# A change to a kernel

A Trainium2 kernel in Tile. Each change is traced through the code before it is run; then its result is given, and at the end why.

## The inputs

From the reference program:

~~~python
D_MODEL = 1024
BATCH = 1
SEQ = 512
DEPTH = 2
N_MIXERS = 2
PLE_DIM = 256
D_FF = 4 * D_MODEL
EPS = 1e-6
HG_KDIM = 128
HG_HEADS = D_MODEL // HG_KDIM
HG_VDIM = D_MODEL // HG_HEADS
HG_QK = HG_HEADS * HG_KDIM
HG_V = HG_HEADS * HG_VDIM
HG_CHUNK = 64
N_HGRN = (DEPTH + 1) // 2
MLA_HEADS = 16
MLA_Q_RANK = 384
MLA_KV_RANK = 256
MLA_NOPE = 128
MLA_ROPE = 64
MLA_V = 128
ROPE_BASE = 10000.0
Q_BLOCK = 128
N_MLA = DEPTH // 2
DEPTH_2 = 1
N_MEM = 256
MIX_WIDTH = D_MODEL
DA_WIDTH = MIX_WIDTH // 2
CV_WIDTH = MIX_WIDTH - DA_WIDTH
DA_HEADS = 4
DA_VDIM = DA_WIDTH // DA_HEADS
DA_QKDIM = DA_VDIM // 2
ROT_DIM = DA_QKDIM // 4
ROPE_THETA = 500000.0
CV_KERNEL = 31
X_HEADS = 4
X_HEAD_DIM = D_MODEL // X_HEADS
D_FF_2 = 2816
FFN_KERNEL = 3
Q_COLS = DA_HEADS * 2 * DA_QKDIM
K_COLS = DA_HEADS * 2 * DA_QKDIM
V_COLS = DA_HEADS * DA_VDIM
CV_COLS = 2 * CV_WIDTH
IN_COLS = Q_COLS + K_COLS + V_COLS + CV_COLS
_drawn_inputs = setup_inputs
def setup_inputs(seed=0):
    out = dict(first_inputs(seed))
    for name, value in second_inputs(seed + 1).items():
        if name != "x":
            out[name + "_2"] = value
    return out
def setup_inputs(seed=0):
    import zlib
    import numpy as np
    out = dict(_drawn_inputs(seed))
    spreads = {}
    factors = {'mla_q_norm': 7.23,
     'norm_mix_g_2': 8.0,
     'lam_q1_2': 8.0,
     'lam_k1_2': 8.0,
     'lam_q2_2': 8.0,
     'lam_k2_2': 8.0,
     'subln_g_2': 8.0,
     'cv_dw_b_2': 8.0,
     'cv_ln_g_2': 8.0,
     'cv_ln_b_2': 8.0,
     'norm_cross_g_2': 8.0,
     'norm_mem_g_2': 8.0,
     'norm_ffn_g_2': 8.0,
     'norm_final_g_2': 2.857}
    for name, (base, spread) in spreads.items():
        noise = np.random.default_rng([zlib.crc32(name.encode()), seed]).standard_normal(out[name].shape)
        drawn = base * np.exp(spread * noise) if base else spread * noise
        out[name] = __import__('jax').numpy.asarray(drawn.astype(out[name].dtype))
    for name, factor in factors.items():
        out[name] = (out[name] * factor).astype(out[name].dtype)
    return out
~~~

## The kernel

This version passes the check below. Parts that the changes do not touch are left out, as marked.

~~~python
from contextlib import ExitStack
import numpy as np
import concourse.bass as bass
import concourse.tile as tile
from concourse import mybir
from concourse._compat import with_exitstack
from concourse.masks import make_identity
F32 = mybir.dt.float32
F32R = mybir.dt.float32r
I32 = mybir.dt.int32
U8 = mybir.dt.uint8
AF = mybir.ActivationFunctionType
ALU = mybir.AluOpType
AX = mybir.AxisListType
MUL, ADD, SUB, MAX = ALU.mult, ALU.add, ALU.subtract, ALU.max
P = 128
S = 512
D = 1024
KT = D // P
NT = S // P
EPS = 1e-6
HALF = [slice(0, 256), slice(256, 512)]
FULL = slice(0, 512)
# ... lines 24 to 34 left out
def kernel_body(ctx: ExitStack, tc: tile.TileContext, I: dict, out: bass.AP, stop=None, dump=None):
    nc = tc.nc
    PSUM = bass.MemoryType.PSUM
    def pool(st, name, bufs=1, **kw):
        return st.enter_context(tc.tile_pool(name=name, bufs=bufs, **kw))
    const = pool(ctx, "const")
    wraw = pool(ctx, "wraw", 2)
    wsp = pool(ctx, "wsp", 6)
# ... lines 43 to 45 left out
    small = pool(ctx, "small", 4)
    banks = {}
    bank_st = [None]
    def psum_plan(**plan):
        if bank_st[0] is not None:
            bank_st[0].close()
        bank_st[0] = ExitStack()
        banks.clear()
        for name, bufs in plan.items():
            banks[name] = bank_st[0].enter_context(
                tc.tile_pool(name="ps_" + name, bufs=bufs, space=PSUM, reuse_waits="tile"))
    ctx.callback(lambda: bank_st[0].close())
    psum_plan(mm=6, st=2)
    def phase():
        st = ExitStack()
        return st
    def ppool(st, name, bufs=1, **kw):
        return st.enter_context(tc.tile_pool(name=name, bufs=bufs, reuse_waits="tile", **kw))
    act, dve, pe, dma = nc.scalar, nc.vector, nc.tensor, nc.sync
    def r32(ap):
        return ap.bitcast(F32)
    def bank(name="mm"):
        return banks[name].tile([P, 512], F32, tag=name, name=name)
    def sbank():
        return bank("st")
    def T(dtype=F32):
        return tmp.tile([P, 512], dtype, tag="t", name="t")
    def xtile(dtype=F32R):
        return xp.tile([P, 512], dtype, tag="x", name="x")
    ident = const.tile([P, P], F32, name="ident")
    make_identity(nc, ident)
    ones = const.tile([P, 2], F32, name="ones")
# ... lines 78 to 83 left out
        raw = const.tile([P, P], F32, tag="graw", name="graw", bufs=2)
# ... lines 85 to 88 left out
        ps = sbank()
# ... lines 90 to 101 left out
    def gcol(name, i):
        return gains[name][:, i:i + 1]
    def rsqrt_col(ms_ps, n, inv_d, tag="y"):
        ms = small.tile([P, n], F32, tag="ms", name="ms")
        dve.tensor_scalar(ms, ms_ps, inv_d, EPS, op0=MUL, op1=ADD)
        yi = small.tile([P, n], I32, tag="yi", name="yi")
        dve.tensor_scalar(yi, ms.bitcast(I32), -0.5, 0x5F1FFFF9, op0=MUL, op1=ADD)
        y = yi.bitcast(F32)
        for it, (c0, c1) in enumerate(RSQRT_STEPS):
            a = small.tile([P, n], F32, tag="nr_a", name="nr_a")
            dve.scalar_tensor_tensor(a, ms, c1, y, op0=MUL, op1=MUL)
            b = small.tile([P, n], F32, tag="nr_b", name="nr_b")
            dve.tensor_tensor(b, a, y, op=MUL)
            y2 = small.tile([P, n], F32, tag=tag if it else "nr_y", name="nr_y")
            dve.scalar_tensor_tensor(y2, b, c0, y, op0=ADD, op1=MUL)
            y = y2
        return y
# ... lines 119 to 122 left out
    def bcast(ps, c0, y, nt, y0=0):
        for i in range(nt):
            pe.matmul(ps[:, c0 + i * P:c0 + (i + 1) * P], lhsT=y[:, y0 + i:y0 + i + 1].to_broadcast([P, P]),
                      rhs=ident, start=True, stop=True)
    def sqacc(acc, src, first, sl, src_sl=None):
        s = src[:, sl if src_sl is None else src_sl]
        if first:
            act.activation(acc[:, sl], s, AF.Square)
        else:
            sq = T()
            act.activation(sq[:, sl], s, AF.Square)
            dve.tensor_tensor(acc[:, sl], acc[:, sl], sq[:, sl], op=ADD)
    def rstd_of(acc, sl, inv_d, tag="y"):
        t0, nt = sl.start // P, (sl.stop - sl.start) // P
        ps = sbank()
        col_sums(ps, 0, acc, t0, nt)
        return rsqrt_col(ps[:, :nt], nt, inv_d, tag)
    def wload(src, eng=None):
        raw = wraw.tile([P, 2048], F32, tag="raw", name="raw")
        shp = src.shape
        n = 1
        for s in shp[1:]:
            n *= s
        v = raw[:, :n]
        if len(shp) == 3:
            v = v.rearrange("p (a b) -> p a b", a=shp[1])
        elif len(shp) == 4:
            v = v.rearrange("p (a b c) -> p a b c", a=shp[1], b=shp[2])
        (eng or dma).dma_start(out=v, in_=src)
        return v
    def wsplit(src):
        a, b = src.shape[1], src.shape[2]
        hi = wsp.tile([P, 1024], F32R, tag="hi", name="hi")
        lo = wsp.tile([P, 1024], F32R, tag="lo", name="lo")
# ... lines 157 to 159 left out
        dve.tensor_tensor(lv, src, r32(hv), op=SUB)
# ... lines 161 to 163 left out
    def col_units(w, c0, ncols, cw=128):
        v = wview(w)
        kt = v.shape[1]
        per = 2048 // kt
        res = []
        for c in range(c0, c0 + ncols, per):
            n = min(per, c0 + ncols - c)
            raw = wload(v[:, :, c:c + n])
            for u in range(0, n, 1024 // kt):
                un = min(1024 // kt, n - u)
                res.append(wsplit(raw[:, :, u:u + un]))
        return res
    def mm3(ps, a, b, start, stop):
        m = pe.matmul(ps, lhsT=a[0], rhs=b[0], start=start, stop=False)
        pe.matmul(ps, lhsT=a[0], rhs=b[1], start=False, stop=False)
        pe.matmul(ps, lhsT=a[1], rhs=b[0], start=False, stop=stop)
        return m
    def ws(u, k, c=slice(0, 128)):
        return u[0][:, k, c], u[1][:, k, c]
    def xs(x, k, sl=FULL):
        return x[0][k][:, sl], x[1][k][:, sl]
    def split_act(dst, src, sl=FULL, scale=None):
        hi, lo = dst
        if scale is None:
            act.copy(hi[:, sl], src)
            dve.tensor_tensor(lo[:, sl], src, r32(hi[:, sl]), op=SUB)
        else:
            act.activation(hi[:, sl], src, AF.Copy, scale=scale)
            dve.scalar_tensor_tensor(lo[:, sl], src, scale, r32(hi[:, sl]), op0=MUL, op1=SUB)
# ... lines 193 to 202 left out
    def vtile(tag):
        return vec.tile([P, S], F32, tag=tag, name=tag, bufs=1 if tag == "bc" else 2)
    def done(tag, src, tiles=KT):
        if stop == tag:
            for i in range(tiles):
                dma.dma_start(out=out[i], in_=src[i])
            return True
        return False
    def bc_sbuf(acc, inv_d, dst, sl=FULL, scale=None):
        y = rstd_of(acc, sl, inv_d)
        nt = (sl.stop - sl.start) // P
        ps = sbank()
# ... lines 215 to 220 left out
        ps = sbank()
# ... lines 222 to 236 left out
            raw = wraw.tile([P, 2048], F32, tag="raw", name="raw")
# ... lines 238 to 243 left out
    with ExitStack() as st:
        xin = ppool(st, "xin", 4)
        xt = [xin.tile([P, D], F32, tag="xin", name="xin") for _ in range(NT)]
# ... lines 247 to 262 left out
        for t in range(NT):
            sq = xin.tile([P, D], F32, tag="sqx", name="sqx", bufs=1)
            act.activation(sq, xt[t], AF.Square, accum_out=ms0[:, t:t + 1])
        rs = rsqrt_col(ms0, NT, 1.0 / D)
    st = phase()
# ... lines 268 to 312 left out
    psum_plan(go=1, gu=2, ga=2, st=1, mm=2)
    def hg_v(pr):
        raw = wload(wview(hgw)[:, :, 3072 + pr * 256:3072 + (pr + 1) * 256])
# ... lines 316 to 328 left out
    def hg_proj(hd):
        us = hg_u.pop(hd) if hd in hg_u else hg_units(hd)
        res = []
# ... lines 332 to 356 left out
    def gla(hd):
# ... lines 358 to 431 left out
        sq = T()
# ... lines 433 to 436 left out
        ps = sbank()
        bcast(ps, 0, y, NT)
        yt = xtile(F32)
        dve.tensor_tensor(yt, og, ps, op=MUL)
# ... lines 441 to 460 left out
    xy = new_x()
# ... lines 462 to 464 left out
    psum_plan(mm=6, st=2)
    def sq_tile(sl):
        return T()
    def proj_post(w, x, gpost, i0, gpre, j0, mt, evac, pre):
        acc = vtile("acc")
        units = col_units(w, 0, 512)
        pss = [bank() for _ in range(4)]
# ... lines 472 to 477 left out
        units = col_units(w, 512, 512)
        acc2 = vtile("acc") if gpre is not None else None
        xn = None
        for sl in HALF:
# ... lines 482 to 487 left out
            if xn is None:
                xn = new_x()
# ... lines 490 to 493 left out
    def by_halves(units, x, n):
        pss = [bank() for _ in range(n)]
# ... lines 496 to 503 left out
    def mlp(i, x, acc_in, first_units, pre, mid=None):
        w1, w2 = I["w_mlp_in"][i], I["w_mlp_out"][i]
        w2v = wview(w2)
        with ExitStack() as st:
# ... lines 508 to 512 left out
            def make_u(c, n, ps):
# ... lines 514 to 517 left out
                hi, lo = xtile(), xtile()
# ... lines 519 to 522 left out
            def w1_step(c):
                units = first_units if c == 0 else col_units(w1, c * 512, 512)
                if c == 0:
                    pss = by_halves(units, x, 4)
# ... lines 527 to 535 left out
            def w2_units(c):
                res = []
# ... lines 538 to 541 left out
            def w2_step(c):
                units = w2_units(c)
# ... lines 544 to 560 left out
            units = w2_units(7)
            u = us.pop(7)
            acc = vtile("acc")
            xn = None
            for sl in HALF:
# ... lines 566 to 572 left out
                if xn is None:
                    xn = new_x()
# ... lines 575 to 581 left out
            acc = vtile("acc")
            acc2 = vtile("acc")
            def gate(n, ps, sl, first):
# ... lines 585 to 587 left out
                sqacc(acc, m[n], first, sl)
            pss = by_halves(units_g, xn, 4)
            for n in range(4):
                gate(n, pss[n], FULL, n == 0)
            units = col_units(wg, 512, 512)
            x2 = None
            for sl in HALF:
                for n in range(4):
                    ps = bank()
                    for k in range(KT):
                        mm3(ps[:, 0:256], ws(units[n], k), xs(xn, k, sl), k == 0, k == KT - 1)
# ... lines 599 to 605 left out
    def ple_e(i, ep):
        wp = wview(I["w_ple_proj"][i])
        pin = wraw.tile([P, 2048], F32, tag="raw", name="raw")
        pv = pin[:, :1024].rearrange("p (t d) -> p t d", t=NT)
        dma.dma_start(out=pv, in_=I["p"][i, 0].rearrange("(t p) d -> p t d", p=P))
        px = ([], [])
        for k in range(2):
            ps = sbank()
            for t in range(NT):
                pe.transpose(ps[:, t * P:(t + 1) * P], pv[:, t, k * P:(k + 1) * P], ident)
            a, b = T(F32R), T(F32R)
            split_act((a, b), ps)
            px[0].append(a)
            px[1].append(b)
        raw = wload(wp)
        units = [wsplit(raw[:, :, q * 512:(q + 1) * 512]) for q in range(2)]
        e = []
        for n in range(KT):
            ps = bank()
            for k in range(2):
                mm3(ps, ws(units[n // 4], k, slice((n % 4) * P, (n % 4 + 1) * P)), xs(px, k), k == 0, k == 1)
            et = ep.tile([P, S], F32, tag="e", name="e")
            act.copy(et, ps)
            e.append(et)
        return e
    with ExitStack() as st:
        mp = ppool(st, "mp0", 8)
        mt = [mp.tile([P, S], F32, tag="m", name="m") for _ in range(KT)]
        x, acc, nxt = proj_post(I["hg_w_out"][0], xy, "post_mix_norm", 0, "pre_mlp_norm", 0, mt, evac_copy,
                                lambda: col_units(I["w_mlp_in"][0], 0, 512))
    if done("mix0", h):
        return
    def mla_in_units():
        wi = wview(I["mla_w_in"][0])
        raw = wload(wi[:, :, 384:640])
        units = [wsplit(raw[:, :, 0:128]), wsplit(raw[:, :, 128:256])]
        raw = wload(wi[:, :, 640:704])
        kr_hi = wsp.tile([P, 1024], F32R, tag="hi", name="hi").rearrange("p (a b) -> p a b", a=8)
        kr_lo = wsp.tile([P, 1024], F32R, tag="lo", name="lo").rearrange("p (a b) -> p a b", a=8)
        for c in (slice(0, 64), slice(64, 128)):
            act.copy(kr_hi[:, :, c], raw)
            dve.tensor_tensor(kr_lo[:, :, c], raw, r32(kr_hi[:, :, c]), op=SUB)
        units.append((kr_hi, kr_lo))
        units += col_units(I["mla_w_in"][0], 0, 384)
        return units
# ... lines 651 to 656 left out
    def trig(dst, ang, turn, sc):
        dve.tensor_scalar(sc, ang, 1.0 / TWO_PI, turn, op0=MUL, op1=ADD)
        dve.tensor_scalar(sc, sc, MAGIC, None, op0=ADD)
        dve.tensor_scalar(sc, sc, -MAGIC, None, op0=ADD)
        dve.scalar_tensor_tensor(dst, sc, -C1, ang, op0=MUL, op1=ADD)
        dve.scalar_tensor_tensor(dst, sc, -C2, dst, op0=MUL, op1=ADD)
        dve.scalar_tensor_tensor(dst, sc, -C3, dst, op0=MUL, op1=ADD)
        if turn:
            dve.tensor_scalar(dst, dst, turn * TWO_PI, None, op0=ADD)
        dve.tensor_scalar(dst, dst, PI_LO, -PI_LO, op0=ALU.min, op1=MAX)
        act.activation(dst, dst, AF.Sin)
    trig_st = phase()
    trigp = ppool(trig_st, "trigp")
    tabs = {}
    def mla_tables():
        cosT = trigp.tile([P, S], F32, name="cosT")
        sinT = trigp.tile([P, S], F32, name="sinT")
        posi = T(I32)
        nc.gpsimd.dma_start(out=posi, in_=I["positions"][0:1, :].to_broadcast([P, S]))
        ang = T()
        dve.tensor_copy(ang, posi)
        dve.tensor_scalar(ang, ang, ctab[:, 0:1], None, op0=MUL)
        sc = T()
        trig(cosT, ang, 0.25, sc)
        sc = T()
# ... lines 682 to 684 left out
    x, acc, units = mlp(0, x, acc, nxt, mla_in_units, mla_tables)
    if x is None:
        return
    if done("ple0", h):
        return
    hsave = ctx.enter_context(tc.tile_pool(name="hsave", bufs=1, space=bass.MemoryType.DRAM)).tile(
        [KT, P, S], F32, name="hsave")
    for f in range(KT):
        nc.gpsimd.dma_start(out=hsave[f], in_=h[f])
    h_st[0].close()
    stA = phase()
    op_ = ppool(stA, "oTp", 16, side="right")
    oT = []
    st = phase()
    tp = ppool(st, "tp", 4)
    pq = ppool(st, "pq", 3)
    cosT, sinT = tabs["cos"], tabs["sin"]
    bc = vtile("bc")
    def rope(t, sl=FULL):
        sw = T()
        for j in range(4):
            o = j ^ 1
            act.copy(sw[32 * j:32 * j + 32, sl], t[32 * o:32 * o + 32, :])
        r = T()
        dve.tensor_tensor(r[:, sl], t, cosT[:, sl], op=MUL)
        dve.tensor_tensor(sw[:, sl], sw[:, sl], sinT[:, sl], op=MUL)
        dve.tensor_tensor(r[:, sl], r[:, sl], sw[:, sl], op=ADD)
        return r
    krh, krl = xtile(), xtile()
    ckv, cq = new_x(2), new_x(3)
    def lat_norm(tiles, dst, gname, width, sl):
        acc = vtile("acc")
        for j, t in enumerate(tiles):
            sqacc(acc, t, j == 0, sl)
        y = rstd_of(acc, sl, 1.0 / width)
        ps = sbank()
        bcast(ps, 0, y, 2)
        for j, t in enumerate(tiles):
            dve.tensor_tensor(t[:, sl], t[:, sl], ps[:, 0:256], op=MUL)
            split_act((dst[0][j], dst[1][j]), t[:, sl], sl, gcol(gname, j))
    for sl in HALF:
        lat = []
        for a in range(0, 6, 2):
            pss = [bank(), bank()]
            for k in range(KT):
                for c in range(2):
                    mm3(pss[c][:, 0:256], ws(units[a + c], k), xs(x, k, sl), k == 0, k == KT - 1)
            if a == 0:
                bc_sbuf(acc, 1.0 / D, bc, sl)
            for c in range(2):
                t = (tp.tile([P, S], F32, tag="pt", name="lat") if a + c < 4
                     else pq.tile([P, S], F32, tag="p", name="lat"))
                dve.tensor_tensor(t[:, sl], pss[c][:, 0:256], bc[:, sl], op=MUL)
# ... lines 738 to 742 left out
        split_act((krh, krl), kr[:, sl], sl)
    wuq = wview(I["mla_w_uq"][0]).rearrange("p k (g h c) -> p g k h c", h=2, c=192)
    wukv = wview(I["mla_w_ukv"][0])
    SCALE = 192.0 ** -0.5
    heads = {}
    def wsplit4(src):
        a, b, c = src.shape[1:]
        n = a * b * c
        hi = wsp.tile([P, 1024], F32R, tag="hi", name="hi")
        lo = wsp.tile([P, 1024], F32R, tag="lo", name="lo")
        hv = hi[:, :n].rearrange("p (a b c) -> p a b c", a=a, b=b)
        lv = lo[:, :n].rearrange("p (a b c) -> p a b c", a=a, b=b)
        act.copy(hv, src)
        dve.tensor_tensor(lv, src, r32(hv), op=SUB)
        return hv, lv
    def evac_split(ps, alloc=None):
        a, b = xtile(), xtile()
        split_act((a, b), ps)
        return a, b
    def mla_prep(g):
        raw = wraw.tile([P, 2048], F32, tag="raw", name="raw")
        rv = raw[:, :1152].rearrange("p (k h c) -> p k h c", k=3, h=2)
        dma.dma_start(out=raw[:, :1152].rearrange("p (k n) -> p k n", k=3),
                      in_=wview(I["mla_w_uq"][0])[:, :, g * 384:(g + 1) * 384])
        un = wsplit4(rv[:, :, :, 0:128])
        ur = wsplit4(rv[:, :, :, 128:192])
        raw2 = wload(wukv[:, :, g * 512:(g + 1) * 512])
        uk = wsplit(raw2)
        qst, vs = [], []
        def rope_part():
            ps = sbank()
            for k in range(3):
                mm3(ps, (ur[0][:, k].rearrange("p h c -> p (h c)"), ur[1][:, k].rearrange("p h c -> p (h c)")),
                    xs(cq, k), k == 0, k == 2)
            qr = rope(ps)
            for j in range(2):
                own, oth = slice(64 * j, 64 * j + 64), slice(64 - 64 * j, 128 - 64 * j)
                q = xtile()
                act.copy(q[own, :], qr[own, :])
                dve.tensor_tensor(q[oth, :], qr[own, :], r32(q[own, :]), op=SUB)
                qst.append(q)
        def v_part():
            for b in range(2):
                ps = sbank()
                for tt in range(2):
                    t = 2 * b + tt
                    for k in range(2):
                        hv = uk[0][:, k].rearrange("p (h c) -> p h c", h=2)[:, :, 128:256]
                        lv = uk[1][:, k].rearrange("p (h c) -> p h c", h=2)[:, :, 128:256]
                        mm3(ps[:, tt * 256:(tt + 1) * 256].rearrange("p (h c) -> p h c", h=2),
                            xs(ckv, k, slice(t * P, (t + 1) * P)), (hv, lv), k == 0, k == 1)
                vs.append(evac_split(ps))
        def head_part(j):
            ps = sbank()
            for k in range(2):
                mm3(ps, ws(uk, k, slice(j * 256, j * 256 + 128)), xs(ckv, k), k == 0, k == 1)
            kn = evac_split(ps)
            ps = sbank()
            for k in range(3):
                mm3(ps, (un[0][:, k, j], un[1][:, k, j]), xs(cq, k), k == 0, k == 2)
# ... lines 803 to 805 left out
    psum_plan(st=2, sc=3, pt=2, o=1)
    def mla_attn(hd):
        qn, qs, kn, vs = heads.pop(hd)
        j = hd % 2
        o_ps = bank("o")
        for hf in range(2):
            hi = tp.tile([P, 4, 256], F32R, tag="pt", name="pt")
            lo = tp.tile([P, 4, 256], F32R, tag="pt", name="pt")
            for qq in range(2):
                qb = 2 * hf + qq
                c = slice(qb * P, (qb + 1) * P)
                ps = bank("sc")
                mm3(ps, (qn[0][:, c], qn[1][:, c]), kn, True, False)
                pe.matmul(ps, lhsT=qs[:, c], rhs=krh, start=False, stop=False)
                pe.matmul(ps, lhsT=qs[:, c], rhs=krl, start=False, stop=True)
                mx = small.tile([P, 1], F32, tag="mx", name="mx")
                dve.tensor_reduce(mx, ps, axis=AX.X, op=MAX)
                nb = small.tile([P, 1], F32, tag="nb", name="nb")
                dve.tensor_scalar(nb, mx, -SCALE, None, op0=MUL)
                p_ = pq.tile([P, S], F32, tag="p", name="p")
                sm = small.tile([P, 1], F32, tag="sm", name="sm")
                act.activation(p_, ps, AF.Exp, bias=nb, scale=SCALE, accum_out=sm)
                rc = small.tile([P, 1], F32, tag="rc", name="rc")
                dve.reciprocal(rc, sm)
                dve.tensor_scalar(p_, p_, rc, None, op0=MUL)
                pt = bank("pt")
                for kt in range(4):
                    pe.transpose(pt[:, kt * P:(kt + 1) * P], p_[:, kt * P:(kt + 1) * P], ident)
                ptv = pt.rearrange("p (k q) -> p k q", k=4)
                qc = slice(qq * P, (qq + 1) * P)
                act.copy(hi[:, :, qc], ptv)
                dve.tensor_tensor(lo[:, :, qc], ptv, r32(hi[:, :, qc]), op=SUB)
            for kt in range(4):
                vo = (kt % 2) * 256 + j * P
                v = vs[kt // 2]
                mm3(o_ps[:, HALF[hf]], (v[0][:, vo:vo + P], v[1][:, vo:vo + P]), (hi[:, kt, :], lo[:, kt, :]),
                    kt == 0, kt == 3)
        o = op_.tile([P, S], F32, tag="oT", name="oT")
        act.copy(o, o_ps)
# ... lines 845 to 861 left out
    st.close()
    trig_st.close()
    if done("mlao", oT, 16):
        stA.close()
        return
    psum_plan(mm=6, st=2)
    wov = wview(I["mla_w_o"][0])
    st = phase()
    mp = ppool(st, "mp1", 8)
    mt = [mp.tile([P, S], F32, tag="m", name="m") for _ in range(KT)]
    xo = new_x()
    for k in range(8):
        split_act((xo[0][k], xo[1][k]), oT[k])
    for c in range(4):
        raw = wload(wov[:, 0:8, c * 256:(c + 1) * 256])
        for n in range(2):
            u = wsplit(raw[:, :, n * P:(n + 1) * P])
            ps = bank()
            for k in range(8):
                mm3(ps, ws(u, k), xs(xo, k), k == 0, k == 7)
            act.copy(mt[2 * c + n], ps)
    xo = new_x()
    for k in range(8):
        split_act((xo[0][k], xo[1][k]), oT[8 + k])
    stA.close()
    open_h()
    for f in range(KT):
        nc.gpsimd.dma_start(out=h[f], in_=hsave[f])
    def evac_add(dst, ps, n, sl):
        dve.tensor_tensor(dst[:, sl], dst[:, sl], ps, op=ADD)
    x, acc, nxt = proj_post(I["mla_w_o"][0][1024:2048], xo, "post_mix_norm", 8, "pre_mlp_norm", 8, mt, evac_add,
                            lambda: col_units(I["w_mlp_in"][1], 0, 512))
    st.close()
    if done("mix1", h):
        return
    w2iv = wview(I["w_in_2"][0])
    def u_units(jj):
        res = []
        for base in (1536, 2048):
            raw = wload(w2iv[:, :, base + jj * 256:base + (jj + 1) * 256])
            res.append([wsplit(raw[:, :, n * P:(n + 1) * P]) for n in range(2)])
        return [res[0][0], res[1][0], res[0][1], res[1][1]]
    x, acc, units = mlp(1, x, acc, nxt, lambda: u_units(0))
    if x is None:
# ... lines 906 to 916 stand in the diff
    lamv = msk.tile([P, 4, 64], F32, name="lamv")
    for j, n in enumerate(("lam_q1_2", "lam_k1_2", "lam_q2_2", "lam_k2_2")):
        nc.gpsimd.dma_start(out=lamv[:, j, :], in_=I[n][0:1, :].to_broadcast([P, 64]))
    lpair = lamv.rearrange("p (a b) d -> p a b d", b=2)
    dve.tensor_tensor(lpair[:, :, 0, :], lpair[:, :, 0, :], lpair[:, :, 1, :], op=MUL)
    lsum2 = small.tile([P, 2], F32, tag="lsum2", name="lsum2")
    dve.tensor_reduce(lsum2, lpair[:, :, 0, :], axis=AX.X, op=ADD)
    act.activation(lsum2, lsum2, AF.Exp)
    lam = msk.tile([P, 1], F32, name="lam")
    LAM_INIT = 0.8 - 0.6
    dve.tensor_scalar(lam, lsum2[:, 0:1], lsum2[:, 1:2], LAM_INIT, op0=SUB, op1=ADD)
    gsub = msk.tile([P, 1], F32, name="gsub")
    dve.tensor_scalar(gsub, gains["subln_g_2"], 1.0 - LAM_INIT, None, op0=MUL)
    posi = small.tile([P, NT], I32, tag="posi", name="posi")
    nc.gpsimd.dma_start(out=posi, in_=I["positions_2"][0].rearrange("(t p) -> p t", p=P))
    posf = small.tile([P, NT], F32, tag="posf", name="posf")
    dve.tensor_copy(posf, posi)
    ang2 = msk.tile([P, NT, 8], F32, name="ang2")
    cos2 = msk.tile([P, NT, 8], F32, name="cos2")
    sin2 = msk.tile([P, NT, 8], F32, name="sin2")
    scr2 = msk.tile([P, NT, 8], F32, name="scr2")
    for t in range(NT):
        dve.tensor_scalar(ang2[:, t, :], ctab[:, 4:12], posf[:, t:t + 1], None, op0=MUL)
    trig(cos2, ang2, 0.25, scr2)
    trig(sin2, ang2, 0.0, scr2)
    neg = msk.tile([P, P], F32, name="neg")
    nc.gpsimd.memset(neg, 0.0)
# ... lines 944 to 946 left out
    conv = []
    cw = gains["cv_dw_w_2"]
    def gate_conv(j, ps1, ps2):
        t1 = pp.tile([P, S], F32, tag="p", name="t1")
        dve.tensor_tensor(t1, ps1, bc, op=MUL)
        t2 = pp.tile([P, S], F32, tag="p", name="t2")
        dve.tensor_tensor(t2, ps2, bc, op=MUL)
        act.activation(t2, t2, AF.Sigmoid)
        c = cp.tile([P, S + 30], F32, tag="c", name="c")
        nc.gpsimd.memset(c[:, 0:30], 0.0)
        dve.tensor_tensor(c[:, 30:], t1, t2, op=MUL)
        cpad.append(c)
    def conv_taps(j, k0, k1):
        c = cpad[j]
        if k0 == 0:
            conv.append(cvp.tile([P, S], F32, tag="cv", name="cv"))
            act.activation(conv[j], c[:, 0:S], AF.Identity, scale=cw[:, j:j + 1], bias=gcol("cv_dw_b_2", j))
            k0 = 1
        for k in range(k0, k1):
            dve.scalar_tensor_tensor(conv[j], c[:, k:k + S], cw[:, 4 * k + j:4 * k + j + 1], conv[j], op0=MUL, op1=ADD)
    for jj in range(2):
        pss = by_halves(units if jj == 0 else u_units(jj), x, 4)
        for n in range(2):
            gate_conv(2 * jj + n, pss[2 * n], pss[2 * n + 1])
    def tok_proj(c0):
        pss = [bank() for _ in range(NT)]
        for q in range(2):
            raw = wload(w2iv[:, 4 * q:4 * q + 4, c0:c0 + 512])
            for uu in range(2):
                u = wsplit(raw[:, 2 * uu:2 * uu + 2, :])
                for kk in range(2):
                    k = 4 * q + 2 * uu + kk
                    for t in range(NT):
                        mm3(pss[t], xs(x, k, slice(t * P, (t + 1) * P)), ws(u, kk, FULL), k == 0, k == KT - 1)
        return pss
# ... lines 982 to 988 stand in the diff
            cb = cos2[:, t:t + 1, :].to_broadcast([P, 8, 8])
            sb = sin2[:, t:t + 1, :].to_broadcast([P, 8, 8])
            r = [sp2.tile([P, 8, 8], F32, tag=f"r{n}", name=f"r{n}") for n in range(4)]
            g = nc.gpsimd
            g.tensor_tensor(r[0], t1, cb, op=MUL)
            g.tensor_tensor(r[1], t2, sb, op=MUL)
            g.tensor_tensor(r[2], t2, cb, op=MUL)
            g.tensor_tensor(r[3], t1, sb, op=MUL)
            g.tensor_tensor(t1, r[0], r[1], op=SUB)
            g.tensor_tensor(t2, r[2], r[3], op=ADD)
            toks.append(q)
        res = []
        for j in range(4):
            ps = bank()
            for t in range(NT):
                pe.transpose(ps[:, t * P:(t + 1) * P], toks[t][:, j * P:(j + 1) * P], ident)
            o = xtile(F32)
            act.copy(o, ps)
            res.append(o)
# ... lines 1008 to 1024 stand in the diff
            rc = small.tile([P, 2], F32, tag="rc2", name="rc2")
            sm = small.tile([P, 2], F32, tag="sm2", name="sm2")
# ... lines 1027 to 1033 stand in the diff
                dve.tensor_reduce(mx, ps[:, :n], axis=AX.X, op=MAX)
                nb = small.tile([P, 1], F32, tag="nb", name="nb")
                dve.tensor_scalar(nb, mx, -0.125, None, op0=MUL)
                p_ = pp.tile([P, S], F32, tag="p", name="p")
                act.activation(p_[:, :n], ps[:, :n], AF.Exp, bias=nb, scale=0.125, accum_out=sm[:, c:c + 1])
                ps_.append(p_)
            dve.reciprocal(rc, sm)
            dve.tensor_tensor(rc[:, 1:2], rc[:, 1:2], lam, op=MUL)
# ... lines 1042 to 1062 stand in the diff
        act.activation(og, o, AF.Copy, scale=gsub)
        y = rstd_of(sq, FULL, 1.0 / 128)
        ps = sbank()
        bcast(ps, 0, y, NT)
        dve.tensor_tensor(og, og, ps, op=MUL)
        a, b = xtile(), xtile()
        split_act((a, b), og)
        xy[0].append(a)
# ... lines 1071 to 1155 stand in the diff
    def mxs(k, sl):
        o = 256 * (k % 2)
        return mx_[0][k // 2][:, o + sl.start:o + sl.stop], mx_[1][k // 2][:, o + sl.start:o + sl.stop]
    def kvtile():
        return kvp.tile([P, S], F32R, tag="kv", name="kv")
    for hh in range(4):
        us = col_units(I["w_ckv_2"][0], hh * 256, 256)
        ps = bank()
        for e in range(2):
            for k in range(KT):
                mm3(ps[:, HALF[e]], ws(us[e], k), mxs(k, HALF[0]), k == 0, k == KT - 1)
        t = T()
        dve.tensor_tensor(t.rearrange("p (e m) -> p e m", e=2), ps.rearrange("p (e m) -> p e m", e=2),
                          mbc[:, 0:256].rearrange("p (e m) -> p e m", e=1).to_broadcast([P, 2, 256]), op=MUL)
        a, b = kvtile(), kvtile()
        split_act((a, b), t)
        mk.append((a, b))
    wckv = wview(I["w_ckv_2"][0])
    for c in range(2):
        pss = [bank(), bank()]
        for q in range(2):
            raw = wload(wckv[:, 4 * q:4 * q + 4, 1024 + c * 512:1024 + (c + 1) * 512])
            for uu in range(2):
                u = wsplit(raw[:, 2 * uu:2 * uu + 2, :])
                for kk in range(2):
                    k = 4 * q + 2 * uu + kk
# ... lines 1182 to 1190 stand in the diff
        return
    qx = ([], [])
    for q in range(2):
        units = col_units(I["w_cq_2"][0], q * 512, 512)
        pss = [bank() for _ in range(4)]
        for k in range(KT):
            for n in range(4):
                mm3(pss[n], ws(units[n], k), xs(x, k), k == 0, k == KT - 1)
        if q == 0:
            bc = vtile("bc")
            bc_sbuf(acc, 1.0 / D, bc)
        for n in range(4):
            t = T()
            dve.tensor_tensor(t, pss[n], bc, op=MUL)
            a, b = xtile(), xtile()
            split_act((a, b), t)
            qx[0].append(a)
            qx[1].append(b)
    xo = ([], [])
    st = phase()
    pp = ppool(st, "pp2", 2)
    def cross_head(hh):
        os_ = [bank(), bank()]
        for hf in range(2):
            ps = sbank()
            for qq in range(2):
                c = slice((2 * hf + qq) * P, (2 * hf + qq + 1) * P)
                for e in range(2):
                    mm3(ps[:, HALF[qq]], xs(qx, 2 * hh + e, c), (mk[hh][0][:, HALF[e]], mk[hh][1][:, HALF[e]]),
                        e == 0, e == 1)
            mx = small.tile([P, 2], F32, tag="mx2", name="mx2")
            dve.tensor_reduce(mx, ps.rearrange("p (q m) -> p q m", q=2), axis=AX.X, op=MAX)
            nb = small.tile([P, 2], F32, tag="nb2", name="nb2")
            dve.tensor_scalar(nb, mx, -1.0 / 16, None, op0=MUL)
            sm = small.tile([P, 2], F32, tag="sm2", name="sm2")
            p_ = pp.tile([P, S], F32, tag="p", name="p")
            for qq in range(2):
                act.activation(p_[:, HALF[qq]], ps[:, HALF[qq]], AF.Exp, bias=nb[:, qq:qq + 1], scale=1.0 / 16,
                               accum_out=sm[:, qq:qq + 1])
            rc = small.tile([P, 2], F32, tag="rc2", name="rc2")
            dve.reciprocal(rc, sm)
            for qq in range(2):
                dve.tensor_scalar(p_[:, HALF[qq]], p_[:, HALF[qq]], rc[:, qq:qq + 1], None, op0=MUL)
            pt = bank()
            for qq in range(2):
                for m_ in range(2):
                    pe.transpose(pt[:, m_ * 256 + qq * P:m_ * 256 + (qq + 1) * P],
                                 p_[:, qq * 256 + m_ * P:qq * 256 + (m_ + 1) * P], ident)
            a, b = T(F32R), T(F32R)
            split_act((a, b), pt)
            for e in range(2):
                for m_ in range(2):
                    v = mv[2 * (hh // 2) + m_]
                    o = (hh % 2) * 256 + e * P
                    mm3(os_[e][:, HALF[hf]], (v[0][:, o:o + P], v[1][:, o:o + P]),
                        (a[:, HALF[m_]], b[:, HALF[m_]]), m_ == 0, m_ == 1)
        for e in range(2):
            a, b = xtile(), xtile()
            split_act((a, b), os_[e])
            xo[0].append(a)
            xo[1].append(b)
    for hh in range(4):
        cross_head(hh)
    st.close()
    stc.close()
    x, acc = proj_residual(I["w_co_2"][0], xo, "norm_ffn_g_2")
    if done("cross", h):
        return
    st = phase()
    fp = ppool(st, "fp", 6)
    bc = vtile("bc")
    fw = [gains["ffn_tap0"], gains["ffn_tap1"], gains["ffn_tap2"]]
    wupv = wview(I["w_up_2"][0])
    wdv = wview(I["w_down_2"][0])
    zs = {}
    def ffn_conv(ch, ps):
        u = fp.tile([P, S + 2], F32, tag="u", name="u")
        nc.gpsimd.memset(u[:, 0:2], 0.0)
        dve.tensor_tensor(u[:, 2:], ps, bc, op=MUL)
        y = T()
        act.activation(y, u[:, 2:], AF.Copy, scale=fw[2][:, ch:ch + 1])
        for k in (1, 0):
            dve.scalar_tensor_tensor(y, u[:, k:k + S], fw[k][:, ch:ch + 1], y, op0=MUL, op1=ADD)
        return y
    def up_tile(j, pa, pb):
        a = ffn_conv(j, pa)
        act.activation(a, a, AF.Silu)
        b = ffn_conv(22 + j, pb)
        dve.tensor_tensor(a, a, b, op=MUL)
        hi, lo = xtile(), xtile()
        split_act((hi, lo), a)
        zs[j] = (hi, lo)
    def up_step(jj):
        us = []
        for base in (0, 2816):
            raw = wload(wupv[:, :, base + jj * 256:base + (jj + 1) * 256])
            us.append([wsplit(raw[:, :, n * P:(n + 1) * P]) for n in range(2)])
        if jj == 0:
            pss = [[bank() for _ in range(2)] for _ in range(2)]
            for k in range(KT):
                for n in range(2):
                    for ab in range(2):
                        mm3(pss[n][ab], ws(us[ab][n], k), xs(x, k), k == 0, k == KT - 1)
            bc_sbuf(acc, 1.0 / D, bc)
            for n in range(2):
                up_tile(n, *pss[n])
            return
        for n in range(2):
            ps = []
            for ab in range(2):
                b = bank()
                for k in range(KT):
                    mm3(b, ws(us[ab][n], k), xs(x, k), k == 0, k == KT - 1)
                ps.append(b)
            up_tile(2 * jj + n, *ps)
    def down_units(g, nk):
        cols = 1024 // nk
        res = []
        for q in range(512 * nk * 2 // 2048):
            w = 2048 // nk
            raw = wload(wdv[:, 4 * g:4 * g + nk, q * w:(q + 1) * w])
            res += [wsplit(raw[:, :, u * cols:(u + 1) * cols]) for u in range(2)]
        return res, cols // P
    def down_step(g, nk):
        units, per = down_units(g, nk)
        z = ([zs[4 * g + k][0] for k in range(nk)], [zs[4 * g + k][1] for k in range(nk)])
        for n in range(KT):
            ps = bank()
            for k in range(nk):
                mm3(ps, ws(units[n // per], k, slice((n % per) * P, (n % per + 1) * P)), xs(z, k), k == 0, k == nk - 1)
            dve.tensor_tensor(h[n], h[n], ps, op=ADD)
# ... lines 1322 to 1325 left out
    units, per = down_units(5, 2)
    z = ([zs[20][0], zs[21][0]], [zs[20][1], zs[21][1]])
    acc = vtile("acc")
    st.close()
    st = phase()
    outp = ppool(st, "outp", 4)
    for sl in HALF:
        for n in range(KT):
            ps = bank()
            for k in range(2):
                mm3(ps[:, 0:256], ws(units[n // per], k, slice((n % per) * P, (n % per + 1) * P)), xs(z, k, sl),
                    k == 0, k == 1)
            dve.tensor_tensor(h[n][:, sl], h[n][:, sl], ps[:, 0:256], op=ADD)
            sqacc(acc, h[n], n == 0, sl)
            act.activation(h[n][:, sl], h[n][:, sl], AF.Copy, scale=gcol("norm_final_g_2", n))
        y = rstd_of(acc, sl, 1.0 / D, tag="yf")
        for i in range(2):
            t = sl.start // P + i
            ot = outp.tile([P, D], F32, tag="o", name="o")
            for q in range(2):
                ps = bank()
                for f in range(4):
                    pe.transpose(ps[:, f * P:(f + 1) * P], h[4 * q + f][:, t * P:(t + 1) * P], ident)
                act.activation(ot[:, q * 512:(q + 1) * 512], ps, AF.Copy, scale=y[:, i:i + 1])
            dma.dma_start(out=out[0, t * P:(t + 1) * P, :], in_=ot)
    st.close()
_IN_ORDER = [
    "x", "p", "positions", "pre_mix_norm", "post_mix_norm", "pre_mlp_norm", "post_mlp_norm", "w_mlp_in", "w_mlp_out",
    "w_ple_proj", "w_ple_gate", "ple_norm", "hg_lb_logits", "hg_w_in", "hg_o_norm", "hg_w_out", "mla_w_in",
    "mla_q_norm", "mla_w_uq", "mla_kv_norm", "mla_w_ukv", "mla_w_o", "mem_2", "positions_2", "norm_mix_g_2", "w_in_2",
    "lam_q1_2", "lam_k1_2", "lam_q2_2", "lam_k2_2", "subln_g_2", "cv_dw_w_2", "cv_dw_b_2", "cv_ln_g_2", "cv_ln_b_2",
    "w_out_2", "norm_cross_g_2", "norm_mem_g_2", "w_cq_2", "w_ckv_2", "w_co_2", "norm_ffn_g_2", "w_up_2",
    "ffn_dw_w_2", "w_down_2", "norm_final_g_2",
]
_OUTS = [((1, S, D), "float32")]
# ... lines 1361 to 1374 left out
~~~

## The check

Each version is built for the chip and then run in the instruction-level simulator with its race detector on. The run must end, and the outputs must be finite and agree with the reference within bounds. A version can fail by a data race, a semaphore race, a deadlock, NaN or inf, wrong values, a read of memory that it has not written, or a refusal by the build. The simulator fills memory that was never written with NaN and refuses most reads of bytes that still belong to an earlier tile. Tile gives a tile its slot at its first write; tiles of one tag take their slots in the order in which the code first writes them, while other ready work may be reordered; a deadlock over slots is found when the kernel is built.

## Change 1, to the kernel above

~~~diff
--- before.py
+++ after.py
@@ -906,11 +906,13 @@
         return
     if done("ple1", h):
         return
+    stc = phase()
+    kvp = ppool(stc, "kvp", 8)
     st = phase()
     cp = ppool(st, "cp", 4)
     cvp = ppool(st, "cvp", 4)
-    pp = ppool(st, "pp", 6)
-    sp2 = ppool(st, "sp2", 4)
+    pp = ppool(st, "pp", 3)
+    sp2 = ppool(st, "sp2", 2)
     msk = ppool(st, "msk", 1)
     bc = vtile("bc")
     rs = bc_sbuf(acc, 1.0 / D, bc)
@@ -982,7 +984,7 @@
     def roped(pss):
         toks = []
         for t in range(NT):
-            q = pp.tile([P, S], F32, tag="p", name="q")
+            q = xtile(F32)
             act.activation(q, pss[t], AF.Copy, scale=rs[:, t:t + 1])
             qv = q.rearrange("p (c d) -> p c d", d=64)
             t1, t2 = qv[:, :, 0:8], qv[:, :, 8:16]
@@ -1008,17 +1010,16 @@
         return res
     kTt = roped(tok_proj(512))
     qTt = roped(tok_proj(0))
-    conv_taps(0, 0, 31)
     vps = tok_proj(1024)
     vtok = []
     for t in range(NT):
-        a, b = xtile(), xtile()
-        split_act((a, b), vps[t], FULL, rs[:, t:t + 1])
-        vtok.append((a, b))
+        v = xtile(F32)
+        act.activation(v, vps[t], AF.Copy, scale=rs[:, t:t + 1])
+        vtok.append(v)
+    psum_plan(s=2, at=1, o=1, mm=2, st=2)
     xy = ([], [])
     def diff_head(j):
-        AT = {0: (bank(), 0), 1: (bank(), 0), 2: (bank(), 0)}
-        AT[3] = (AT[1][0], 384)
+        at = [xtile(F32) for _ in range(NT)]
         for i in range(NT):
             n = (i + 1) * P
             qb = slice(i * P, n)
@@ -1027,7 +1028,7 @@
             ps_ = []
             for c in range(2):
                 rr = slice(64 * c, 64 * c + 64)
-                ps = sbank()
+                ps = bank("s")
                 pe.matmul(ps[:, :n], lhsT=qTt[j][rr, qb], rhs=kTt[j][rr, :n], start=True, stop=True)
                 dve.tensor_tensor(ps[:, qb], ps[:, qb], neg, op=ADD)
                 mx = small.tile([P, 1], F32, tag="mx", name="mx")
@@ -1042,21 +1043,15 @@
             dve.tensor_scalar(ps_[1][:, :n], ps_[1][:, :n], rc[:, 1:2], None, op0=MUL)
             a = ps_[0]
             dve.scalar_tensor_tensor(a[:, :n], a[:, :n], rc[:, 0:1], ps_[1][:, :n], op0=MUL, op1=SUB)
+            b = bank("at")
             for kb in range(i + 1):
-                b, o = AT[kb]
-                o += (i - kb) * P
-                pe.transpose(b[:, o:o + P], a[:, kb * P:(kb + 1) * P], ident)
-        at = []
-        for b, w in ((AT[0][0], 512), (AT[1][0], 512), (AT[2][0], 256)):
-            hi, lo = xtile(), xtile()
-            split_act((hi[:, :w], lo[:, :w]), b[:, :w], slice(0, w))
-            at.append((hi, lo))
-        at.append(at[1])
-        o = bank()
+                pe.transpose(b[:, kb * P:(kb + 1) * P], a[:, kb * P:(kb + 1) * P], ident)
+            for kb in range(i + 1):
+                act.copy(at[kb][:, qb], b[:, kb * P:(kb + 1) * P])
+        o = bank("o")
         for kb in range(4):
-            w, off = S - kb * P, AT[kb][1]
-            mm3(o[:, kb * P:S], (vtok[kb][0][:, j * P:(j + 1) * P], vtok[kb][1][:, j * P:(j + 1) * P]),
-                (at[kb][0][:, off:off + w], at[kb][1][:, off:off + w]), kb == 0, kb == 3)
+            pe.matmul(o[:, kb * P:S], lhsT=vtok[kb][:, j * P:(j + 1) * P], rhs=at[kb][:, kb * P:S], start=(kb == 0),
+                      stop=(kb == 3))
         sq = T()
         act.activation(sq, o, AF.Square)
         og = T()
@@ -1071,85 +1066,21 @@
         xy[1].append(b)
     for j in range(4):
         diff_head(j)
-        if j < 3:
-            conv_taps(j + 1, 0, 31)
-    def tile_sums(tiles):
-        ps = sbank()
-        for t in range(NT):
-            for j, c in enumerate(tiles):
-                pe.matmul(ps[:, t:t + 1], lhsT=c[:, t * P:(t + 1) * P], rhs=ones[:, 0:1], start=(j == 0),
-                          stop=(j == len(tiles) - 1))
-        return ps
-    ps = tile_sums(conv)
-    mu = small.tile([P, NT], F32, tag="mu", name="mu")
-    dve.tensor_scalar(mu, ps[:, :NT], 1.0 / 512, None, op0=MUL)
-    ps = sbank()
-    bcast(ps, 0, mu, NT)
-    sqs = []
-    for j in range(4):
-        dve.tensor_tensor(conv[j], conv[j], ps, op=SUB)
-        sq = pp.tile([P, S], F32, tag="p", name="sq")
-        act.activation(sq, conv[j], AF.Square)
-        sqs.append(sq)
-    ps = tile_sums(sqs)
-    y = rsqrt_col(ps[:, :NT], NT, 1.0 / 512)
-    ps = sbank()
-    bcast(ps, 0, y, NT)
-    for j in range(4):
-        dve.tensor_tensor(conv[j], conv[j], ps, op=MUL)
-        act.activation(conv[j], conv[j], AF.Silu, scale=gcol("cv_ln_g_2", j), bias=gcol("cv_ln_b_2", j))
-        a, b = xtile(), xtile()
-        split_act((a, b), conv[j])
-        xy[0].append(a)
-        xy[1].append(b)
-    st.close()
-    if stop == "y2":
-        with ExitStack() as s9:
-            q9 = ppool(s9, "q9", 8)
-            yy = []
-            for k in range(8):
-                t = q9.tile([P, S], F32, tag="q9", name="q9")
-                dve.tensor_tensor(t, r32(xy[0][k]), r32(xy[1][k]), op=ADD)
-                yy.append(t)
-            done("y2", yy)
-        return
-    def proj_residual(w, xin, gname, kt_order=range(KT)):
-        acc = vtile("acc")
-        xn = ([], [])
-        for q in range(2):
-            units = col_units(w, q * 512, 512)
-            pss = [bank() for _ in range(4)]
-            for k in range(KT):
-                for n in range(4):
-                    mm3(pss[n], ws(units[n], k), xs(xin, k), k == 0, k == KT - 1)
-            for n in range(4):
-                f = 4 * q + n
-                dve.tensor_tensor(h[f], h[f], pss[n], op=ADD)
-                a, b = xtile(), xtile()
-                split_act((a, b), h[f], FULL, gcol(gname, f))
-                xn[0].append(a)
-                xn[1].append(b)
-                sqacc(acc, h[f], f == 0, FULL)
-        return xn, acc
-    stc = phase()
-    kvp = ppool(stc, "kvp", 16)
-    st = phase()
-    minp = ppool(st, "minp", 2)
     macc = vtile("acc")
     min_ = []
     for t in range(2):
-        m_ = minp.tile([P, D], F32, tag="min", name="min")
-        nc.gpsimd.dma_start(out=m_, in_=I["mem_2"][0, t * P:(t + 1) * P, :])
-        min_.append(m_)
+        for q in range(2):
+            m_ = xtile(F32)
+            dma.dma_start(out=m_, in_=I["mem_2"][0, t * P:(t + 1) * P, q * 512:(q + 1) * 512])
+            min_.append(m_)
     mx_ = ([xtile() for _ in range(4)], [xtile() for _ in range(4)])
     for f in range(KT):
         ps = sbank()
         for t in range(2):
-            pe.transpose(ps[:, t * P:(t + 1) * P], min_[t][:, f * P:(f + 1) * P], ident)
+            pe.transpose(ps[:, t * P:(t + 1) * P], min_[2 * t + f // 4][:, f % 4 * P:(f % 4 + 1) * P], ident)
         o = HALF[f % 2]
         split_act((mx_[0][f // 2], mx_[1][f // 2]), ps[:, 0:256], o, gcol("norm_mem_g_2", f))
         sqacc(macc, ps, f == 0, HALF[0])
-    st.close()
     mbc = T()
     mrs = bc_sbuf(macc, 1.0 / D, mbc, HALF[0])
     mk, mv = [], []
@@ -1182,9 +1113,70 @@
                     for t in range(2):
                         mm3(pss[t], mxs(k, slice(t * P, (t + 1) * P)), ws(u, kk, FULL), k == 0, k == KT - 1)
         for t in range(2):
-            a, b = kvtile(), kvtile()
+            a, b = xtile(), xtile()
             split_act((a, b), pss[t], FULL, mrs[:, t:t + 1])
             mv.append((a, b))
+    for j in range(4):
+        conv_taps(j, 0, 31)
+    def tile_sums(tiles):
+        ps = sbank()
+        for t in range(NT):
+            for j, c in enumerate(tiles):
+                pe.matmul(ps[:, t:t + 1], lhsT=c[:, t * P:(t + 1) * P], rhs=ones[:, 0:1], start=(j == 0),
+                          stop=(j == len(tiles) - 1))
+        return ps
+    ps = tile_sums(conv)
+    mu = small.tile([P, NT], F32, tag="mu", name="mu")
+    dve.tensor_scalar(mu, ps[:, :NT], 1.0 / 512, None, op0=MUL)
+    ps = sbank()
+    bcast(ps, 0, mu, NT)
+    sqs = []
+    for j in range(4):
+        dve.tensor_tensor(conv[j], conv[j], ps, op=SUB)
+        sq = pp.tile([P, S], F32, tag="p", name="sq")
+        act.activation(sq, conv[j], AF.Square)
+        sqs.append(sq)
+    ps = tile_sums(sqs)
+    y = rsqrt_col(ps[:, :NT], NT, 1.0 / 512)
+    ps = sbank()
+    bcast(ps, 0, y, NT)
+    for j in range(4):
+        dve.tensor_tensor(conv[j], conv[j], ps, op=MUL)
+        act.activation(conv[j], conv[j], AF.Silu, scale=gcol("cv_ln_g_2", j), bias=gcol("cv_ln_b_2", j))
+        a, b = xtile(), xtile()
+        split_act((a, b), conv[j])
+        xy[0].append(a)
+        xy[1].append(b)
+    st.close()
+    psum_plan(mm=6, st=2)
+    if stop == "y2":
+        with ExitStack() as s9:
+            q9 = ppool(s9, "q9", 8)
+            yy = []
+            for k in range(8):
+                t = q9.tile([P, S], F32, tag="q9", name="q9")
+                dve.tensor_tensor(t, r32(xy[0][k]), r32(xy[1][k]), op=ADD)
+                yy.append(t)
+            done("y2", yy)
+        return
+    def proj_residual(w, xin, gname, kt_order=range(KT)):
+        acc = vtile("acc")
+        xn = ([], [])
+        for q in range(2):
+            units = col_units(w, q * 512, 512)
+            pss = [bank() for _ in range(4)]
+            for k in range(KT):
+                for n in range(4):
+                    mm3(pss[n], ws(units[n], k), xs(xin, k), k == 0, k == KT - 1)
+            for n in range(4):
+                f = 4 * q + n
+                dve.tensor_tensor(h[f], h[f], pss[n], op=ADD)
+                a, b = xtile(), xtile()
+                split_act((a, b), h[f], FULL, gcol(gname, f))
+                xn[0].append(a)
+                xn[1].append(b)
+                sqacc(acc, h[f], f == 0, FULL)
+        return xn, acc
     x, acc = proj_residual(I["w_out_2"][0], xy, "norm_cross_g_2")
     if done("mix2", h):
         stc.close()
~~~

### Trace

1. The diff, hunk by hunk.
- Pools: `stc`/`kvp` (8 buffers) now opens before the mixer's `st`; `pp` goes 6 to 3, `sp2` 4 to 2.
- `roped`: `q` moves from `pp` to an F32 `xtile`.
- After `roped`: `conv_taps(0, 0, 31)` goes; `vtok` becomes one F32 tile per token block; `psum_plan(s=2, at=1, o=1, mm=2, st=2)` is added.
- `diff_head`: four F32 `at` xtiles, score banks from `s`, transposes into `at`, output in `o`, single fp32 matmuls replacing `mm3`.
- Memory block: moved before the convolution norm; input loaded as four `[P, 512]` xtiles through `dma`; `minp` removed.
- `mv`: from `kvtile()` to `xtile()`.
- Convolution taps, `tile_sums`, LayerNorm and `proj_residual`: moved behind the memory block, then `st.close()` and `psum_plan(mm=6, st=2)`.

2. PSUM plan. The new one is 2+1+1+2+2 = 8 banks, the number available. `vps` is evacuated by the four activations before the plan changes. Does the memory block need more than two `mm` banks? The key loop takes one `bank()` at a time, the value loop takes `pss = [bank(), bank()]`, and both are read before the next `c`. `proj_residual` takes four, after the plan returns to `mm=6`. The bank counts close.

3. Attention indices. At i=0 the transpose writes `b[:, 0:128]` and the copy fills `at[0][:, 0:128]`. At i=2, kb=0..2 fill `at[0..2][:, 256:384]`. At i=3 all four receive 384:512. Is any unwritten column read? The matmul for kb reads `at[kb][:, kb*P:S]`; for kb=2 that is 256:512, written at i=2 and i=3. For kb=3 it is 384:512, written at i=3. Nothing stale is read.

4. Accumulation into `o`. kb=0 starts over columns 0:512 and sets every bit; kb=1..3 add onto 128:512, 256:512 and 384:512. The transposes in `at` do not rely on accumulation, and each 128-column block is written once. By the Trainium skill's PSUM page, a start clears bits and not data, so earlier transposed blocks survive. Both operands are F32, like the `qTt`/`kTt` pair, and are written in full. This arithmetic closes.

5. Slots of tag `x`. `proj_post` holds 16 input tiles and a 16-tile `xn` across the halves, so at least 32 slots exist although the pool's line is left out. New peaks: token projection, x 16 + K 4 + q 4 + Q 4 = 28. Values, 16+8+4 = 28. Heads, 12 + at 4 + at most 8 of `xy`, plus some overlap. Memory, `xy` 8 + `min_` 4 + `mx_` 8 = 20, later 8+8+8 = 24. `proj_residual`, `xy` 16 + `mv` 8 + first half of `xn` 8 = 32; the second half is written after the q=1 matmuls read `xy`. Cross queries, x 16 + `mv` 8 + 8 = 32, likewise. The supply suffices. A long-lived tile does not block the others: `krh` and `krl` already outlive more than a hundred xtiles in the MLA part.

6. Memory input. `min_[2 * t + f // 4]` with column `f % 4 * P`: t=0, f=0 gives `min_[0]`, columns 0:128; t=1, f=5 gives `min_[3]`, columns 128:256, which is feature 640. The load put `q*512` there, so 512+128 = 640 matches. `mk` takes 4 pairs = 8 `kv` tiles, exactly `kvp`'s 8.

7. Space during the mixer: `kvp` 16384, `cp` 4×2176 = 8704, `cvp` 8192, `pp` 6144, `sp2` 2048, `msk` about 2.1 KiB, together about 43.6 KB. The earlier `kvp`+`minp` phase was 40960. The persistent pools' sizes are left out, so the total cannot be formed, and no overflow is shown.

8. Tag `p`, now three slots. `gate_conv`: t1 and t2 are dead once `c[:, 30:]` is written, so at most two belong to one call. `diff_head`: two `p_` live per i; the next i takes the third slot, and its second waits for `ps_[1]`, last read by the combine. Both advance.

9. The same tag has another user, in the moved LayerNorm: `sq = pp.tile([P, S], F32, tag="p", name="sq")`, for j in range(4), all appended to `sqs`, and only afterwards `ps = tile_sums(sqs)`. Can any of the four be released before the fourth is written? After the attention tiles are free, `sq0`, `sq1` and `sq2` occupy the three slots. `sq3` needs one when `act.activation(sq, conv[3], AF.Square)` writes it. The only readers of `sq0` are the matmuls of `tile_sums`, with t outside and j inside: (t0,j0), (t0,j1), (t0,j2), (t0,j3), (t1,j0), and so on to (t3,j0), the last read of `sq0`. Between the first and last of these stands (t0,j3), which reads `sq3`.

10. Could reordering free a slot? Every one of `sq0`..`sq2` is read in all four t passes, so its release needs matmuls issued behind (t0,j3). These write one PSUM bank from TensorE, for which queue order holds; the matmuls of t1 would have to overtake an unfinished group of t0. That leaves the cycle `sq3` write → slot of `sq0`..`sq2` → t=3 matmuls → (t0,j3) → `sq3` write. If a scheduler did overtake, on a chip t1's `start=True` would clear the bank's bits, and t0's pending add would overwrite instead, giving wrong values. With six slots all four fitted; with three they do not.

11. Rest of the moved code: `tile_sums(conv)` reads four `cv` tiles against `cvp` 4, and `cp` holds four `c` tiles, so both fit. `cpad` is filled before `conv_taps` reads it.

12. Forecast. The attention rewrite, the memory move and the x-slot budget close. The cut of `pp` to 3 meets four simultaneously live `sq` tiles, and the cycle arises from the order in the code, met when slots are assigned at build. A reordered group is the weaker alternative, and a space refusal is not shown by the printed lines. A deadlock over slots is expected.

Verdict before the run: it deadlocks (chance of passing: 5 in 100).

### Result

The version deadlocked.

~~~text
DeadlockException: Deadlock detected!
Tile hi_17999 (needed by I-18001, InstTensorCopy from kernel.py::159) is waiting for a slot of tag 'hi' (without tag= or offset=, a tile's tag is its name) of pool 'wsp' (bufs=6); all of that tag's slots are held by hi_17839, hi_17843, hi_17849, hi_17853, hi_17989, hi_17993.
Tile sq_17756 (needed by I-17757, InstActivation from kernel.py::1137) is waiting for a slot of tag 'p' of pool 'pp' (bufs=3); all of that tag's slots are held by sq_17747, sq_17750, sq_17753.
Tile raw_18149 (needed by I-18150, InstDMACopy from kernel.py::151) is waiting for a slot of tag 'raw' (without tag= or offset=, a tile's tag is its name) of pool 'wraw' (bufs=2); all of that tag's slots are held by raw_17997, raw_18139.
If the tiles on a line above must be live at the same time, raise bufs= for their tag or give some of them another tag.
  line 1363, in kernel: with tile.TileContext(nc) as tc:
~~~

## Trying a fix

Step 9 found this: `sq_17756` waits for tag `p` of `pp` (bufs=3), held by `sq_17747`, `sq_17750`, `sq_17753`. The `hi` and `raw` lines likely follow from the stalled projection. A fourth slot is needed; tag `x` can supply it without enlarging `pp`.

~~~diff
--- before.py
+++ after.py
@@ -1134,5 +1134,5 @@
     for j in range(4):
         dve.tensor_tensor(conv[j], conv[j], ps, op=SUB)
-        sq = pp.tile([P, S], F32, tag="p", name="sq")
+        sq = xtile(F32)
         act.activation(sq, conv[j], AF.Square)
         sqs.append(sq)
~~~

All four squares get slots of tag `x`, so the fourth no longer waits for its own readers. Live there are 8 `xy`, 8 `mv`, 4 squares and at most 8 `mx_` tiles: 28 of at least 32. The squares die in `tile_sums`, before `proj_residual` reaches 32. No bytes are added to a pool. What remains is a space total or a numeric error that the deadlock hid; success is likely. Chance of passing: 84 in 100.

The patched version passed the check.

The pass confirms that the four squares fit in tag `x` and that no second fault fails the check; the patched version was not run on a chip. The patch cures the fault for the check. It gives up four `x` slots until `tile_sums` ends and keeps the cut of `pp`. The forecast's "at least 32" is inferred from `proj_post` and `new_x`, whose lines are left out in part or whole, and the pool's own line is left out too. Four slots in `pp` would take 2048 bytes more per partition.

## Why change 1 failed

Tiles of one tag that are live at the same time need as many slots. The rule comes from the message's advice on `bufs=`; the count of live tiles comes from the code, where `tile_sums` reads every tile of its list in each pass over t. Before the change `pp = ppool(st, "pp", 6)` had room for all four squares.

On a chip. The build stops while the instructions are being ordered, so no program exists and nothing reaches a chip.

The trace in hindsight. The forecast was right, for the right cause. Step 9 decided it by counting four `sq` tiles against three slots, and step 10 closed the escape through reordering.

Step 5 rested on left-out lines: "at least 32 slots exist" for tag `x`, and "more than a hundred xtiles" in the MLA part, of which printed lines show 90 after `krh` and `krl`. Step 7 left the space total open.

The deadlock settled the slot doubt of steps 9 and 10 but gave no values. The patched version passed with the rest of the change in place, so its outputs bear out the attention and memory steps 3, 4 and 6. Its pass also shows that the `x` slots suffice, with four squares added to them, and that the space fits; it does not give the pool's size. The weaker alternative in step 10, reordering, did not come about.

To carry over. When a pool's `bufs` is cut, go through every later user of each of its tags, moved blocks included, and count the tiles that are live at the same time, such as those collected in a list before their first reader runs. A reader that loops over all of them in each pass keeps every one live until its last pass.
